# A change to a kernel

A Trainium2 kernel in raw Bass. Each change is traced through the code before it is run; then its result is given, and at the end why.

## The inputs

From the reference program:

~~~python
D_MODEL = 1024
BATCH = 1
SEQ = 512
DEPTH = 2
N_MIXERS = 2
N_MLA_LAYERS = (DEPTH + 1) // 2
N_SGU_LAYERS = DEPTH // 2
MLA_HEADS = 8
QK_NOPE_DIM = 128
QK_ROPE_DIM = 64
QK_HEAD_DIM = QK_NOPE_DIM + QK_ROPE_DIM
V_HEAD_DIM = 128
Q_LORA_RANK = 256
KV_LORA_RANK = 128
ROPE_THETA = 10000.0
Q_BLOCK = 128
SGU_CHUNK = 128
SGU_WIDTH = 2 * D_MODEL
SGU_GROUPS = 8
SGU_GROUP_DIM = SGU_WIDTH // SGU_GROUPS
FFN_HIDDEN = 4 * D_MODEL
NORM_EPS = 1e-6
LN_EPS = 1e-5
_first_inputs = first_inputs
_narrow_inputs = first_inputs
DEPTH_2 = 4
CTX_LEN = 256
GRID_W = 64
N_MIXERS_2 = 3
N_CONV_LAYERS = (DEPTH_2 + 2) // N_MIXERS_2
N_RWKV_LAYERS = (DEPTH_2 + 1) // N_MIXERS_2
N_ATTN_LAYERS = DEPTH_2 // N_MIXERS_2
CONV_WIDTH = 31
RWKV_HEAD = 64
RWKV_HEADS = D_MODEL // RWKV_HEAD
DECAY_LORA = 64
ICLR_LORA = 64
ATTN_HEAD = 128
ATTN_Q_HEADS = D_MODEL // 64
ATTN_KV_HEADS = ATTN_Q_HEADS // 2
ATTN_GROUP = ATTN_Q_HEADS // ATTN_KV_HEADS
ATTN_QW = ATTN_Q_HEADS * ATTN_HEAD
def setup_inputs(seed=0):
    out = dict(first_inputs(seed))
    for name, value in second_inputs(seed + 1).items():
        if name != "x":
            out[name + "_2"] = value
    return out
def setup_inputs(seed=0):
    import zlib
    import numpy as np
    out = dict(_drawn_inputs(seed))
    spreads = {}
    factors = {'ctx_2': 42.965,
     'c_ctx_2': 22.281,
     'norm_g_2': 8.0,
     'mod_b_2': 8.0,
     'conv_db_2': 8.0,
     'conv_ln_g_2': 8.0,
     'conv_ln_b_2': 8.0,
     'rwkv_w1_2': 64.0,
     'rwkv_w2_2': 64.0,
     'rwkv_a0_2': 8.0,
     'rwkv_a1_2': 8.0,
     'rwkv_a2_2': 8.0,
     'rwkv_k_k_2': 41.72,
     'rwkv_k_a_2': 6.772,
     'rwkv_ln_g_2': 64.0,
     'rwkv_ln_b_2': 64.0,
     'attn_q_g_2': 64.0,
     'attn_k_g_2': 64.0,
     'final_g_2': 8.131,
     'rwkv_w0_2': 8.0,
     'attn_w_in_2': 6.738,
     'attn_w_out_2': 6.753}
    for name, (base, spread) in spreads.items():
        noise = np.random.default_rng([zlib.crc32(name.encode()), seed]).standard_normal(out[name].shape)
        drawn = base * np.exp(spread * noise) if base else spread * noise
        out[name] = jnp.asarray(drawn.astype(out[name].dtype))
    for name, factor in factors.items():
        out[name] = (out[name] * factor).astype(out[name].dtype)
    return out
~~~

## The kernel

This version passes the check below. Parts that the changes do not touch are left out, as marked.

~~~python
from contextlib import ExitStack, contextmanager
import concourse.bass as bass
import numpy as np
from concourse import mybir
P = 128
D = 1024
KD = D // P
SEQ, CTX = 512, 256
ALL = CTX + SEQ
QB = SEQ // P
KB = ALL // P
HALO = 15
# ... lines 13 to 66 left out
        self.name, self.chunks, self.width, self.tiles, self.free = name, chunks, width, tiles, free
# ... lines 68 to 80 left out
    for name, chunks, width, tiles, free in STAGES:
# ... lines 82 to 96 left out
CONSTS = [("ident", 128), ("ones", 128), ("headones", 128), ("swap128", 128), ("swap64", 128), ("causal", 128),
# ... lines 98 to 110 left out
def constants():
# ... lines 112 to 116 left out
    put("ones", np.ones((P, P)))
# ... lines 118 to 136 left out
    before = [i < j, i > j]
# ... lines 138 to 148 left out
class Order:
# ... lines 150 to 156 left out
    def wait(self):
        if self.last is None:
# ... lines 159 to 174 left out
def build(nc, t):
    S = plan()
# ... lines 177 to 180 left out
    with ExitStack() as ctx:
# ... lines 182 to 188 left out
        hn = sb("hn", [P, KD, ALL])
# ... lines 190 to 216 left out
        ident, ones, headones = C("ident"), C("ones"), C("headones")
        lin_ps = pb("lin_ps", [P, 2, 1024])
        sum_ps = pb("sum_ps", [P, 1024])
        out_ps = pb("out_ps", [P, 2, 512])
        SEGS = {ALL: [(0, CTX), (CTX, SEQ)], SEQ: [(CTX, SEQ)]}
        def lt(buf, width):
            return lin_ps[:, buf, 1024 - width:1024]
        def last_cols(v, width):
            return v[:, ALL - width:ALL]
# ... lines 226 to 233 left out
        lin_ev = sem("lin_ev")
# ... lines 235 to 237 left out
        h_ready = sem("h_ready")
# ... lines 239 to 253 left out
        glu_ready, conv_y, conv_sq, conv_s = sem("glu_ready"), sem("conv_y"), sem("conv_sq"), sem("conv_s")
        conv_n, conv_c, conv_l, conv_b, conv_out = sem("conv_n"), sem("conv_c"), sem("conv_l"), sem("conv_b"), sem("conv_out")
# ... lines 256 to 295 left out
        mturn_ps = [sum_ps[:, 0:512], sum_ps[:, 512:1024]]
# ... lines 297 to 315 left out
        up_in = [hn[:, 0:4, CTX:ALL], hn[:, 4:8, CTX:ALL]]
        up_b = [dict(b11=up_in[0][:, :, lo_t], b12=up_in[0][:, :, hi_t], b21=up_in[1][:, :, lo_t], b22=up_in[1][:, :, hi_t],
                     t1=hn[:, 0:4, 0:CTX], t2=hn[:, 4:8, 0:CTX], t3=up_in[0][:, :, hi_t], t4=at(20480, 4, HALF))]
        down_t2 = hn.rearrange("p a b -> p (a b)")[:, 0:4096].rearrange("p (a b) -> p a b", a=16)
# ... lines 320 to 325 left out
        def late_square(n):
# ... lines 327 to 329 left out
            return hn.rearrange("p a b -> p (a b)")[:, lo:lo + SEQ]
# ... lines 331 to 342 left out
        SHIFT = {0: 0, CTX: CTX + HALO}
        SPAN = HALO + ALL
        GLU = 4
        cy, cg = at(0, KD, ALL), at(6144, KD, ALL)
        ypad = at(12288, KD, SPAN + 2 * HALO)
# ... lines 348 to 350 left out
        def tap_weights(t):
            v, u = (xs, t) if t < 16 else (hn, t - 16)
# ... lines 353 to 355 left out
        HAT = {0: 1, CTX: CTX + 3}
        staging = at(18464, 4, ALL)
        w_up2, twa = at(0, 2048), at(2048, 2, ALL)
        lora_ps = [lin_ps[:, 0, :], lin_ps[:, 1, :], sum_ps[:, :]]
# ... lines 360 to 366 left out
        fK = [[v[:, 7, :, :], at((25904, 26720)[b], NCH, CHUNK)] for b, v in enumerate(feats)]
# ... lines 368 to 387 left out
        lerps = [hn, lerp1]
# ... lines 389 to 401 left out
        ez_ps = sum_ps[:, 0:512].rearrange("p (u t) -> p u t", u=UN)
        x_ps, u_ps, m_ps = [by_dir(sum_ps[:, 512 + 128 * i:640 + 128 * i]) for i in range(3)]
# ... lines 404 to 433 left out
        TASK = {n: i for i, n in enumerate(["ks", "kc", "q0", "q1", "sks", "skc", "vs", "sq0", "vc", "sq1", "g0", "va", "g1", "vb"])}
# ... lines 435 to 440 left out
        NI = {n: i for i, n in enumerate(["mla", "ffn0", "sgu", "ffn1", "first", "c0", "rw", "at", "c1", "last"])}
# ... lines 442 to 449 left out
        def _(sp):
            sp.dma_start(con[:, :], t["consts"]).then_inc(in_ready, 16)
            sp.dma_start(vec[:, :], t["vectors"]).then_inc(in_ready, 16)
            sp.dma_start(xs[:, :, CTX:ALL], t["xT"].rearrange("(k p) n -> p k n", p=P)).then_inc(in_ready, 16)
# ... lines 454 to 456 left out
            for name in names:
                if name in Q:
# ... lines 459 to 485 left out
                    if name == "down1":
                        sp.wait_ge(res_ready, 16)
                        sp.dma_start(xs[:, :, 0:CTX], t["ctxT"].rearrange("(k p) n -> p k n", p=P)).then_inc(ctx_in, 16)
# ... lines 489 to 492 left out
                def raws(j):
                    pace = 15 * j - 20
                    for n, (to, a) in enumerate([(k_, 1), (ws[0], 4), (ws[1], 5), (wa[0], 6), (wa[1], 7), (r_, 0)]):
# ... lines 496 to 558 left out
                src = t["w_" + name.replace("_ab", "_in").replace("_g", "_in") if name[:4] == "conv" else "w_" + name]
                def load(r, u, free):
                    if not (isinstance(free, int) and free == 0):
                        sp.wait_ge(lin_mm, free)
                    if name[:4] == "conv" and name[6:] == "ab":
                        w = src[ds(2 * r + u, 1), :, :].rearrange("a p (k n) -> p (a k) n", k=KD)[:, :, 0:256]
                        to = ring[:, s.slot(u), 0:s.width].rearrange("p (k n) -> p k n", k=KD)
                    elif name[:4] == "conv" and name[6:] == "g":
# ... lines 567 to 594 left out
                        for u in range(2):
                            load(r, u, s.tile0 + s.free[u] + (r - 1) * s.tiles)
                for u in range(min(s.chunks, 2)):
                    prev[s.slot(u)] = s.tile(s.rounds - 1, s.free[u])
                if name == "sgu_u":
                    sp.wait_ge(chunk_mm, Q["down0"].chunk1)
                    sp.dma_start(wsT[:, :, :], t["wspT"].rearrange("g s t -> s g t")).then_inc(sgu_in, 16)
                    sp.dma_start(sbs.rearrange("p g t -> p (g t)"), t["bsp"].to_broadcast([P, 1024])).then_inc(sgu_in, 16)
                    sp.dma_start(sgb[:, 0, :], t["sgu_g"].to_broadcast([P, 2048])).then_inc(sgu_in, 16)
                    sp.dma_start(sgb[:, 1, :], t["sgu_b"].to_broadcast([P, 2048])).then_inc(sgu_in, 16)
            sp.wait_ge(h_ready, 80)
            sp.dma_start(t["out"].rearrange("(k p) n -> p k n", p=P), xs[:, :, CTX:ALL]).then_inc(out_sem, 16)
            sp.wait_ge(out_sem, 16)
        @block.tensor
        def _(pe):
            def mm(out, lhsT, rhs, start, stop):
                return pe.matmul(out, lhsT, rhs, start=start, stop=stop)
            pe.wait_ge(in_ready, 16 * LOADS)
            def full_h(k, c0, cw):
                return hn[:, k, c0:c0 + cw]
            def seq_only(v):
                return lambda k, c0, cw: v[:, k, c0 - CTX:c0 - CTX + cw]
            def linear(name, KT, cols, rhs, width=SEQ, wait=None, midway=None):
                s = S[name]
                with rounds(pe, s.rounds) as r:
                    for u in range(2):
                        w = ring[:, s.slot(u), 0:KT * cols].rearrange("p (k n) -> p k n", k=KT)
                        by_tile = name[:4] == "conv" and name[6:] == "g"
                        wt = ring[:, s.slot(u), :].rearrange("p (a k n) -> p a k n", a=4, k=KD)
                        pe.wait_ge(full[s.slot(u)], s.full(r, u))
                        if u == 0 and name in ("sgu_u", "conv0_ab"):
                            pe.wait_ge(bank_ev, 4 * Q["down0" if name == "sgu_u" else "down1"].pair1)
                        if by_tile:
                            pe.wait_ge(gate_full[u], 48 * (1 if name[4] == "0" else 2))
                        for n in range(cols // P):
                            tt = u * (cols // P) + n
                            pe.wait_ge(lin_ev, s.tile(r, tt) - 1)
                            for k in range(KT):
                                if tt == 0:
                                    pe.wait_ge(wait[0], wait[1] - KT + k + 1)
                                for c0, cw in SEGS[width]:
                                    m = mm(lin_ps[:, s.buf(tt), 256 + c0:256 + c0 + cw],
# ... lines 637 to 644 stand in the diff
                            for n in range(4):
                                for v in range(2):
                                    m = mm(mod_ps[:, ds(8 * q + 2 * n + v, 1)], macc[:, v, n * P:(n + 1) * P], ones[:, 0:1], True, True)
                            m.then_inc(mod_mm, 1)
            def norm_sums(nrm, width, src=full_h):
                i = NI[nrm]
                blocks = [0, KD - 1] if nrm in PARTS else range(KD)
                for k in blocks:
                    pe.wait_ge(sq_ready, 8 * i + k + 1)
                    if nrm in PARTS and k == 0:
                        pe.wait_ge(part_sum, PARTS.index(nrm) + 1)
                    for c0, cw in SEGS[width]:
                        m = mm(sum_ps[:, 256 + c0:256 + c0 + cw], ones, src(k, c0, cw), k == 0, k == KD - 1)
                m.then_inc(sum_mm, 1)
            norm_sums("mla", SEQ)
            s = S["dkv"]
            w = ring[:, s.slot(0), 0:KD * 448].rearrange("p (k n) -> p k n", k=KD)
            pe.wait_ge(full[s.slot(0)], s.full(0, 0))
            pe.wait_ge(h_ready, 8)
            for n in range(4):
                if n >= 2:
                    pe.wait_ge(lin_ev, n - 1)
                m_ = P if n < 3 else 64
                for k in range(KD):
                    m = mm(lin_ps[0:m_, n % 2, 512:1024], w[:, k, n * P:n * P + m_], hn[:, k, CTX:ALL], k == 0, k == KD - 1)
                m.then_inc(lin_mm, 1)
            pe.wait_ge(lat_sq, 3)
            for n in range(2):
                m = mm(sum_ps[:, 512:1024], ones, latsq[:, n, :], n == 0, n == 1)
            m = mm(sum_ps[:, 0:512], ones, latsq[:, 2, :], True, True)
            m.then_inc(lat_sum, 1)
            pe.wait_ge(lin_ev, 4)
            mm(lin_ps[:, 0, 512:1024], C("swap64", 64), kr[0:64, :], True, True).then_inc(lin_mm, 1)
            s = S["mla"]
            def bank(h, name):
                n = mtask_no(h, name)
                pe.wait_ge(mp_ev, max(n - 1, 0))
                return mtask_ps[n % 2]
            def project_q(h):
                w = ring[:, s.slot(h), 0:640]
                pe.wait_ge(full[s.slot(h)], s.full(h // 2, h % 2))
                to = bank(h, "qr")
                for k in range(2):
                    m = mm(to[0:64, :], w[:, k * 192 + P:k * 192 + 192], cq[:, k, :], k == 0, k == 1)
                m.then_inc(mp_mm, 1)
                to = bank(h, "qn")
                for k in range(2):
                    m = mm(to, w[:, k * 192:k * 192 + P], cq[:, k, :], k == 0, k == 1)
                m.then_inc(mp_mm, 1)
            def swap_q_project_k(h):
                pe.wait_ge(mp_ev, mtask_no(h, "qr") + 1)
                mm(bank(h, "sw"), C("swap64", 64), mqr[0:64, h % 2, :], True, True).then_inc(mp_mm, 1)
                mm(bank(h, "kn"), ring[:, s.slot(h), 384:512], ckv[:, :], True, True).then_inc(mp_mm, 1)
            def project_v(h):
                to = bank(h, "v")
                for b in range(QB):
                    m = mm(to[:, b * P:(b + 1) * P], ckv[:, b * P:(b + 1) * P], ring[:, s.slot(h), 512:640], True, True)
                m.then_inc(mp_mm, 1)
            def mla_scores(U):
# ... lines 704 to 710 left out
                mm(to, mqn[:, h % 2, q * P:(q + 1) * P], mkn[:, h % 2, 0:n], True, False)
                mm(to, mqr[0:64, h % 2, q * P:(q + 1) * P], kr[0:64, 0:n], False, True).then_inc(ms_mm, 1)
# ... lines 713 to 718 left out
            def mla_weigh(h):
# ... lines 720 to 722 left out
                for b in range(QB):
                    m = mm(out_ps[:, h % 2, b * P:SEQ], mv[:, h % 2, b, :], mprobT[h % 2][:, b, b * P:SEQ], b == 0, b == QB - 1)
# ... lines 725 to 747 left out
            linear("mla_out", KD, 512, seq_only(mla_o), wait=(mh_ev, 8))
            def late_sums(nrm):
                i = NI[nrm]
                pe.wait_ge(part_sum, PARTS.index(nrm) + 1)
                mm(sum_ps[:, 512:1024], ones, late_square(0), True, False)
                pe.wait_ge(sq_ready, 8 * i + KD - 1)
                mm(sum_ps[:, 512:1024], ones, late_square(KD - 2), False, False)
                pe.wait_ge(sq_ready, 8 * i + KD)
                mm(sum_ps[:, 512:1024], ones, late_square(KD - 1), False, True).then_inc(sum_mm, 1)
            def mod_sums(q, acc):
                pe.wait_ge(mod_acc, q + 1)
                for n in range(4):
                    for v in range(2):
                        m = mm(mod_ps[:, 8 * q + 2 * n + v:8 * q + 2 * n + v + 1], acc[:, v, n * P:(n + 1) * P], ones[:, 0:1], True, True)
                m.then_inc(mod_mm, 1)
            def product(name, p, c, to, first, fresh, A, rhs, last=None, ks=range(4)):
# ... lines 764 to 768 left out
                for k in ks:
                    m = mm(to, w[:, k, :], rhs[:, k, :], first and fresh and k == 0, c == b.per - 1 and k == 3 and last is not None)
                if last is not None:
# ... lines 772 to 801 left out
            def ffn(i, nrm):
                up, down = Q[f"up{i}"], Q[f"down{i}"]
                pe.wait_ge(lin_ev, S[RES[nrm]].tile1)
                def up_need(c, t):
                    if t:
                        pe.wait_ge(t_ready, 20 * i + t)
                    else:
                        pe.wait_ge(h_ready, 8 * (NI[nrm] + 1))
# ... lines 810 to 814 left out
                for p in range(up.pairs):
                    pair_products(f"up{i}", p, 0, up_b, up_need)
                    if p == 3:
                        norm_sums(nrm, SEQ, seq_only(fsq[i]))
                    if p in UP_MOD_SUMS:
                        q = UP_MOD_SUMS.index(p)
                        mod_sums(MOD_UP[i] + q, up_macc[q % 2])
                for p in range(down.pairs):
                    for c in range(down.per):
                        pair_products(f"down{i}", p, c, down_b, down_need)
            ffn(0, "ffn0")
            late_sums("sgu")
            linear("sgu_u", KD, 512, full_h, wait=(h_ready, 8 * (NI["sgu"] + 1)))
            s = S["sgu_v"]
            with rounds(pe, s.rounds) as r:
                for u in range(2):
                    w = ring[:, s.slot(u), :].rearrange("p (k n) -> p k n", k=KD)
                    pe.wait_ge(full[s.slot(u)], s.full(r, u))
                    for b in range(QB):
                        pe.wait_ge(lin_ev, s.tile(r, 4 * u + b) - 1)
                        for k in range(KD):
                            m = mm(lt(s.buf(b), SEQ), hn[:, k, CTX + b * P:CTX + (b + 1) * P], w[:, k, :], k == 0, k == KD - 1)
                        m.then_inc(lin_mm, 1)
                    q = MOD_BESIDE["sgu_v"] + 2 * r + u
                    pe.wait_ge(mod_acc, q + 1)
                    for n in range(4):
                        for v in range(2):
                            m = mm(mod_ps[:, ds(8 * q + 2 * n + v, 1)], macc[:, v, n * P:(n + 1) * P], ones[:, 0:1], True, True)
                    m.then_inc(mod_mm, 1)
            s = S["sgu_mix"]
            pe.wait_ge(sgu_n, QB)
            for n in range(16):
                pe.wait_ge(lin_ev, s.tile(0, n) - 1)
                for b in range(QB):
                    m = mm(lin_ps[:, s.buf(n), 512 + b * P:512 + (b + 1) * P], sv[:, b, n * P:(n + 1) * P],
                           wsT[:, n // 2, :], True, True)
                m.then_inc(lin_mm, 1)
            linear("sgu_out", 16, 256, seq_only(su), wait=(sgu_u, 16))
            ffn(1, "ffn1")
            late_sums("first")
            def tap_products():
                pe.wait_ge(diag_ready, TAPS)
                pe.wait_ge(glu_ready, 16)
                lo = SHIFT[CTX]
                for t_ in range(TAPS):
# ... lines 860 to 877 stand in the diff
            for m_, (name, _) in enumerate(LERPS[:4]):
                linear(name, KD, 512, full_cols(lerps[m_ % 2]), ALL, wait=(lerp_ready, 8 * (m_ + 1)))
            s = S["lora"]
            w = ring[:, s.slot(0), 0:2048].rearrange("p (k n) -> p k n", k=KD)
            pe.wait_ge(full[s.slot(0)], s.full(0, 0))
            for n in range(2):
                pe.wait_ge(lerp_ready, 8 * (5 + n))
                pe.wait_ge(lin_ev, s.tile(0, n) - 1)
                for k in range(KD):
                    for c0, cw in SEGS[ALL]:
                        m = mm(lin_ps[:, s.buf(n), 256 + c0:256 + c0 + cw], w[:, k, n * P:(n + 1) * P],
                               lerps[n][:, k, c0:c0 + cw], k == 0, k == KD - 1)
                m.then_inc(lin_mm, 1)
            def lora_up(j):
                s = S["lora"]
                if j == 0:
                    pe.wait_ge(full[s.slot(1)], s.full(0, 1))
                    pe.wait_ge(lin_ev, s.tile(0, 2))
                for q in range(4):
                    m_, rows = 4 * j + q, slice(64 * (q % 2), 64 * (q % 2) + 64)
                    if m_ >= 3:
                        pe.wait_ge(lin_ev, s.tile(0, m_ - 1) + 1)
                    for c0, cw in SEGS[ALL]:
                        m = mm(lora_ps[m_ % 3][:, 256 + c0:256 + c0 + cw],
                               w_up2[rows, 1024 * (q // 2) + P * j:1024 * (q // 2) + P * j + P],
                               twa[rows, q // 2, c0:c0 + cw], True, True)
                    m.then_inc(lin_mm, 1)
            def heads(out, lhsT, rhs, start=True, stop=True):
                for h in HALVES:
                    m = mm(out[h], lhsT[h], rhs[h], start, stop)
                return m
            def crossed(out, lhsT, rhs, start=True, stop=True):
                for n, h in enumerate(HALVES):
                    m = mm(out[HALVES[1 - n]], lhsT[h], rhs[h], start, stop)
                return m
            turn = C("twice")
            pe.wait_ge(in_ready, 16 * (LOADS + 2))
            def key_sums(j):
                pe.wait_ge(kk_sq, j + 1)
                if j:
                    pe.wait_ge(b_ev, 2 * j)
                for n in range(6):
                    m = mm(pair_ps[:, 2 * n:2 * n + 2], bon[:, n * P:(n + 1) * P], headones[:, 0:P:64], True, True)
                m.then_inc(kk_mm, 1)
            def key_spread(j, part):
# ... lines 923 to 926 left out
                for n in range(4 * part, 4 + 2 * part):
                    lo = P * (n - 4 * part)
                    for h, rows in enumerate(HALVES):
                        m = mm(pair_ps[rows, lo:lo + P], kn[:, 1, 2 * n + h:2 * n + h + 1].to_broadcast([P, CHUNK]), ident, True, True)
                m.then_inc(kk_bc, 1)
            def bonus_sums(j):
# ... lines 933 to 937 left out
                mm(spare_ps, headones, bon[:, 0:512], True, True).then_inc(b_mm, 1)
                mm(pair_ps[:, 0:256], headones, bon[:, 512:768], True, True).then_inc(b_mm, 1)
            def values(j, part):
# ... lines 941 to 946 left out
                for n, i in enumerate(range(8) if part == 0 else range(8, NCH)):
                    m = heads(pair_ps[:, CHUNK * n:CHUNK * (n + 1)], v[:, i, :], turn)
                m.then_inc(v_mm, 1)
            def turn_out(j, part):
# ... lines 951 to 960 left out
                y = chunked(hn[:, j, :])
                for n, i in enumerate(range(8) if part == 0 else range(8, NCH)):
# ... lines 963 to 1169 left out
            linear("rw_out", KD, 512, full_h, ALL, wait=(y_done, KD))
            norm_sums("at", ALL, full_cols(atsq))
            s = S["attn"]
            pe.wait_ge(h_ready, 8 * (NI["at"] + 1))
# ... lines 1174 to 1178 left out
            def project(r, name, half):
                seq, of_v = name != "kc" and name != "vc", name[0] in "vg"
                c0, cw = (CTX, SEQ) if seq else (0, CTX)
# ... lines 1182 to 1188 left out
                for k in range(0 if half != 1 else 4, KD if half != 0 else 4):
                    m = mm(to[:, 0:cw], w[:, k, col:col + P], hn[:, k, c0:c0 + cw], k == 0, k == KD - 1)
                if half != 0:
                    m.then_inc(pj_mm, 1)
            def square_sum(r, name, n, v):
                pe.wait_ge(pj_sq, 4 * r + n)
                to = take_bank(r, name)
                mm(to[:, 0:v.shape[1]], ones, v, True, True).then_inc(pj_mm, 1)
            def turn_v(r, name, of, blocks):
                pe.wait_ge(pj_ev, task_no(r, of) + 1)
                to = take_bank(r, name)
                for n, b in enumerate(blocks):
                    m = pe.transpose(to[:, n * P:(n + 1) * P], avT[:, b * P:(b + 1) * P], ident)
                m.then_inc(pj_mm, 1)
            def fill(r, i, part):
# ... lines 1204 to 1217 left out
                if i == 4 and part == 0:
                    square_sum(r, "sks", 2, aksq[:, CTX:ALL])
                    square_sum(r, "skc", 2, aksq[:, 0:CTX])
# ... lines 1221 to 1236 left out
            def scores(U):
# ... lines 1238 to 1245 left out
                for c0, cw in SEGS[ALL]:
                    m = mm(lin_ps[:, score_buf(U), 256 + c0:256 + c0 + cw], aq[r % 2][:, a, q * P:(q + 1) * P], ak[r % 2][:, c0:c0 + cw], True, True)
                m.then_inc(sc_mm, 1)
            def turn(U):
                pe.wait_ge(sc_p, U + 1)
                pe.wait_ge(pt_ev, U)
                for b in range(KB):
                    m = pe.transpose(sum_ps[:, 256 + b * P:256 + (b + 1) * P], probs[U % 2][:, b * P:(b + 1) * P], ident)
                m.then_inc(pt_mm, 1)
            def weigh(h):
# ... lines 1256 to 1258 left out
                for b in range(KB):
                    m = mm(out_ps[:, h % 2, :], av[h // 2 % 2][:, b, :], probsT[h % 2][:, b, :], b == 0, b == KB - 1)
# ... lines 1261 to 1279 left out
            linear("attn_out", 16, 256, seq_only(att_o), wait=(hd_ev, HEADS))
            conv(1, "c1", SEQ)
            norm_sums("last", SEQ)
        @block.scalar
        def _(act):
# ... lines 1285 to 1287 left out
            def f(out, in_, func, **kw):
                return nc.scalar.activation(out, in_, func, **kw)
            def squares(nrm, width, dst=hn):
                for k in range(KD):
                    if nrm in RES:
                        act.wait_ge(lin_ev, S[RES[nrm]].tile0 + k + 1)
                    elif nrm == "c0":
                        act.wait_ge(h_ready, 8 * NI["c0"])
                        act.wait_ge(ctx_in, 16)
                    f(last_cols(dst[:, k, :], width), last_cols(xs[:, k, :], width), ACT.Square).then_inc(sq_ready, 1)
            def root(nrm, width):
                act.wait_ge(sum_mm, NI[nrm] + 1)
                f(last_cols(std, width), sum_ps[:, 1024 - width:1024], ACT.Sqrt, bias=scal(0), scale=1.0 / D).then_inc(std_ready, 1)
# ... lines 1301 to 1319 left out
            for n in range(3):
                f(latsq[:, n, :], dst[n], ACT.Square).then_inc(lat_sq, 1)
# ... lines 1322 to 1324 left out
            f(latr[:, 0, :], sum_ps[:, 512:1024], ACT.Sqrt, bias=scal(0), scale=1.0 / 256).then_inc(lat_std, 1)
            f(latr[:, 1, :], sum_ps[:, 0:512], ACT.Sqrt, bias=scal(0), scale=1.0 / 128).then_inc(lat_std, 1)
# ... lines 1327 to 1368 left out
            def ffn(i, nrm):
                for k in range(KD):
                    act.wait_ge(lin_ev, S[RES[nrm]].tile0 + k + 1)
                    f(fsq[i][:, k, :], xs[:, k, CTX:ALL], ACT.Square).then_inc(sq_ready, 1)
# ... lines 1373 to 1378 left out
                def squared(p):
# ... lines 1380 to 1383 left out
                    for n, k in enumerate((2 * p + 1, 2 * p)):
                        act.wait_ge(act_link, o.last[1] - 1 + n)
                        f(hid[:, k, :], hid[:, k, :], ACT.Square).then_inc(hid_ready, 1)
                for p in range(up.pairs):
# ... lines 1388 to 1390 left out
                    if p == 5:
                        act.wait_ge(sum_mm, NI[nrm] + 1)
                        f(last_cols(std, SEQ), sum_ps[:, 512:1024], ACT.Identity, bias=scal(0), scale=1.0 / D).then_inc(std_ready, 1)
                squared(up.pairs - 1)
                def late_squares(p):
                    for n, k in enumerate((2 * p + 1, 2 * p)):
                        act.wait_ge(res_ready, 8 * i + 2 * p + n + 1)
                        if p == 2:
                            act.wait_ge(mod_mm, MOD_UP[i] + 7)
                        if p == 3:
                            act.wait_ge(chunk_mm, down.chunk1)
                        f(late_square(2 * p + n), xs[:, k, CTX:ALL], ACT.Square).then_inc(sq_ready, 1)
                for p in range(down.pairs):
                    if p:
                        late_squares(p - 1)
                    take_p1(down.pair0 + p)
                late_squares(down.pairs - 1)
            f(cs[:, :, :], cs[:, :, :], ACT.Silu).then_inc(mod_c, 1)
            ffn(0, "ffn0")
            root("sgu", SEQ)
            tiles("sgu_u", 8, lambda s, r, n: f(row(su, 8 * r + n), lt(s.buf(n), SEQ), ACT.Gelu))
            tiles("sgu_v", 8, lambda s, r, n: f(sv[:, n % 4, ds(1024 * r + 512 * (n // 4), 512)], lt(s.buf(n), SEQ), ACT.Gelu))
            for b in range(QB):
                act.wait_ge(sgu_s, b + 1)
                f(smv[:, b, 2:3], smv[:, b, 1:2], ACT.Sqrt, bias=scal(1)).then_inc(sgu_vr, 1)
            ffn(1, "ffn1")
            root("first", SEQ)
            def shift_h(layer, nrm, width, dst):
                for k in range(KD):
                    act.wait_ge(h_mid, 8 * layer + k + 1)
                    for c0, cw in SEGS[width]:
                        v = 1 if c0 == 0 else 0
                        m = f(dst(k, c0, cw), dst(k, c0, cw), ACT.Identity, bias=modv[:, layer, k, v:v + 1])
                    m.then_inc(h_ready, 1)
            def conv(layer, i, nrm, width):
                root(nrm, width)
                shift_h(layer, nrm, width, full_cols(hn))
                s = S[f"conv{i}_ab"]
                takes_over(f"conv{i}_ab")
                for k in range(KD):
                    if k >= GLU:
                        act.wait_ge(glu_ready, 8 * i + k - GLU + 1)
                    for n, (dst_, fn_) in enumerate([(csb, ACT.Sigmoid), (cab, ACT.Copy)]):
# ... lines 1434 to 1442 stand in the diff
                act.wait_ge(conv_s, 2 * i + 1)
                f(last_cols(cmean, width), sum_ps[:, 1024 - width:1024], ACT.Copy, scale=1.0 / D).then_inc(conv_n, 1)
# ... lines 1445 to 1452 stand in the diff
                      bias=V("conv_ln_b_2", 8 * i + k)).then_inc(conv_b, 1)
            squares("c0", ALL)
            conv(0, 0, "c0", ALL)
            squares("rw", ALL)
            root("rw", ALL)
            shift_h(1, "rw", ALL, lambda k, c0, cw: hpad[:, k, HAT[c0]:HAT[c0] + cw])
            n_st = [0]
            def stage(name, tile, func, **kw):
                b, turn = n_st[0] % 4, n_st[0] // 4
                n_st[0] += 1
                s = S[name]
                if turn > KD:
                    act.wait_ge(rated[b], 16 * (turn - KD))
                else:
                    act.wait_ge(stored[b], 16 * turn)
                act.wait_ge(lin_mm, s.tile(0, tile) + 1)
                ps = lora_ps[(tile - 2) % 3][:, 256:1024] if name == "lora" else lt(s.buf(tile), ALL)
                f(staging[:, b, :], ps, func, **kw).then_inc(lin_ev, 1)
            takes_over("rw_r")
            for name, func in (("rw_r", ACT.Copy), ("rw_k", ACT.Copy), ("rw_v", ACT.Copy), ("rw_g", ACT.Silu)):
                for k in range(KD):
                    stage(name, k, func)
            s = S["lora"]
            act.wait_ge(lerp_ready, 48)
            for n, func in enumerate((ACT.Tanh, ACT.Copy)):
                act.wait_ge(lin_mm, s.tile(0, n) + 1)
                f(twa[:, n, :], lt(s.buf(n), ALL), func).then_inc(lin_ev, 1)
            def lora_rates(j):
                for q in range(4):
                    stage("lora", 2 + 4 * j + q, ACT.Sigmoid, bias=V(("rwkv_w0_2", "rwkv_a0_2")[q // 2], 8 * (q % 2) + j))
            def copy(dst, src):
                return f(dst, src, ACT.Copy)
            def key_squares(j):
                act.wait_ge(raw_in[0], 16 * (j + 1))
                act.wait_ge(feat_ready, j)
                act.wait_ge(b_mm, 2 * j)
                f(bon, k_, ACT.Square, scale=par[:, j, 0:1]).then_inc(kk_sq, 1)
            def key_gains(j, d):
                act.wait_ge(raw_in[3 + d], 16 * (j + 1))
                act.wait_ge(feat_ready, j)
                f(kd[d], wa[d], ACT.Identity, scale=par[:, j, 1:2], bias=pder[:, 0, j:j + 1]).then_inc(ka_ready, 1)
            def read_gains(j):
# ... lines 1495 to 1544 left out
            def out_squares(j):
                act.wait_ge(gn_c, j + 1)
                f(chunked(hn[:, j, :]), oacc, ACT.Square).then_inc(gn_sq, 1)
# ... lines 1548 to 1550 left out
            def out_affine(j, part):
                act.wait_ge(y_mm, 2 * j + part + 1)
                lo, n = (0, 512) if part == 0 else (512, 256)
                f(hn[:, j, lo:lo + n], pair_ps[:, 0:n], ACT.Identity, scale=par[:, j, 3:4], bias=par[:, j, 4:5]).then_inc(y_act, 1)
# ... lines 1555 to 1628 left out
            shift_h(2, "at", ALL, full_cols(hn))
# ... lines 1630 to 1635 left out
            def square_copy(r, name, sq, raw):
                ps = task(r, name)[:, 0:raw.shape[1]]
                f(sq, ps, ACT.Square).then_inc(pj_sq, 1)
# ... lines 1639 to 1644 left out
            def evict(r, i, part):
# ... lines 1646 to 1648 left out
                if i == 0 and part == 1:
                    square_copy(r, "ks", aksq[:, CTX:ALL], ak[b][:, CTX:ALL])
                if i == 1 and part == 0:
                    square_copy(r, "kc", aksq[:, 0:CTX], ak[b][:, 0:CTX])
# ... lines 1653 to 1656 left out
                if i == 4 and part == 0:
                    mean_root(r, "sks", akstd[:, CTX:ALL])
                    mean_root(r, "skc", akstd[:, 0:CTX])
                if i == 4 and part == 1:
                    take(r, "vs", avT[:, CTX:ALL], ACT.Copy)
                if i == 5 and part == 0:
                    mean_root(r, "sq0", astd[:, 0, :])
                    take(r, "vc", avT[:, 0:CTX], ACT.Copy)
# ... lines 1665 to 1678 left out
            def take_turned(U):
# ... lines 1680 to 1682 left out
                f(probsT[h % 2][:, :, q * P:(q + 1) * P], sum_ps[:, 256:1024].rearrange("p (b t) -> p b t", b=KB), ACT.Copy).then_inc(pt_ev, 1)
# ... lines 1684 to 1698 left out
            conv(3, 1, "c1", SEQ)
# ... lines 1700 to 1702 left out
        def _(dve):
# ... lines 1704 to 1707 left out
            def rd(width, ready, value):
                dve.wait_ge(ready, value)
                o(nc.vector.reciprocal(last_cols(rstd, width), last_cols(std, width)))
                o.wait()
            def norm(nrm, width, gain, dst, done):
                rd(width, std_ready, NI[nrm] + 1)
# ... lines 1714 to 1734 left out
            def residual(name, per, width=SEQ, layer=None, scaled=False, gain=None):
                s = S[name]
                dve.wait_ge(lin_ev, s.tile0)
                with rounds(dve, s.rounds, beside(name, per if scaled else 0)) as r:
                    for n in range(per):
# ... lines 1740 to 1743 left out
                        if layer is None:
                            x = xs[:, ds(k, 1), CTX:ALL].rearrange("p a b -> p (a b)")
                            if scaled:
                                by = last_cols(std, SEQ)
                                dve.wait_ge(lin_ev, s.tile(r, n))
                                o(nc.vector.tensor_tensor(by, lt(s.buf(n), SEQ), last_cols(rstd, SEQ), ALU.mult))
# ... lines 1750 to 1760 left out
                        if gain is not None:
                            dve.wait_ge(lin_ev, s.tile(r, n) + 1)
                            h = hn[:, ds(k, 1), CTX:ALL].rearrange("p a b -> p (a b)")
                            g = vec[:, ds(VCOL["norm_ffn"] + 8 * gain + k, 1)]
                            nc.vector.tensor_scalar(h, x, g, None, ALU.mult).then_inc(h_ready, 1)
# ... lines 1766 to 1787 left out
            norm("mla", SEQ, lambda k, c0: V("norm_mix", k), full_cols(hn), h_ready)
# ... lines 1789 to 1896 left out
            def ffn(i, nrm):
                up, down = Q[f"up{i}"], Q[f"down{i}"]
                dve.wait_ge(h_ready, 8 * (NI[nrm] + 1))
# ... lines 1900 to 1918 left out
                rd(SEQ, std_ready, NI[nrm] + 1)
                by = last_cols(rstd, SEQ).rearrange("p (a b) -> p a b", a=2)
                for p in range(down.pairs):
# ... lines 1922 to 1928 left out
                    for n, k in enumerate((2 * p + 1, 2 * p)):
                        x = xs[:, k, CTX:ALL].rearrange("p (a b) -> p a b", a=2)
# ... lines 1931 to 1935 left out
            norm("sgu", SEQ, lambda k, c0: V("norm_mix", 8 + k), full_cols(hn), h_ready)
# ... lines 1937 to 1974 left out
            norm("first", SEQ, lambda k, c0: V("final_norm", k), full_cols(xs), h_ready)
# ... lines 1976 to 1983 left out
            def conv(layer, i, nrm, width):
                norm(nrm, width, lambda k, c0: modg[:, layer, k, (1 if c0 == 0 else 0):(2 if c0 == 0 else 1)], full_cols(hn), h_mid)
                s = S[f"conv{i}_ab"]
                for z in (0, HALO + CTX, HALO + SPAN):
                    o(nc.vector.memset(ypad[:, :, z:z + HALO], 0.0))
# ... lines 1989 to 1991 left out
                lo = 0 if width == ALL else SHIFT[CTX]
                def gated(k):
                    dve.wait_ge(lin_ev, s.tile(0, 2 * k + 1) + 1)
                    for c0, cw in SEGS[width]:
                        p0 = HALO + SHIFT[c0]
                        m = nc.vector.tensor_tensor(ypad[:, k, p0:p0 + cw], csb[:, k % GLU, c0:c0 + cw], cab[:, k % GLU, c0:c0 + cw], ALU.mult)
                    o(m, gl)
                def tap(k, t):
                    w = V("conv_dw_2", TAPS * (8 * i + k) + t)
                    x, y = ypad[:, k, lo + t:SPAN + t], yacc[:, k % 2, lo:SPAN]
# ... lines 2002 to 2008 left out
                    else:
                        for c0, cw in SEGS[width]:
                            z = SHIFT[c0]
                            m = stt(cy[:, k, c0:c0 + cw], ypad[:, k, z + t:z + t + cw], w, yacc[:, k % 2, z:z + cw], ALU.mult, ALU.add)
                        o(m, done)
                NEXT = {(0, 14): 2, (0, 24): 3, (1, 4): 4, (1, 15): 5, (1, 26): 6, (2, 2 if i else 6): 7}
                def halved(k):
                    n1 = TAPS // 2 + 1
                    ya, yb = yacc[:, 0, lo:SPAN], yacc[:, 1, lo:SPAN]
                    def x(t_):
                        return ypad[:, k, lo + t_:SPAN + t_], V("conv_dw_2", TAPS * (8 * i + k) + t_)
# ... lines 2020 to 2028 left out
                    o(nc.vector.tensor_tensor(cy[:, k, CTX:ALL], ya, yb, ALU.add), done)
# ... lines 2030 to 2043 left out
                for k in range(KD):
                    nc.vector.tensor_tensor(last_cols(cy[:, k, :], width), last_cols(cy[:, k, :], width), last_cols(cmean, width),
                                            ALU.subtract).then_inc(conv_c, 1)
                rd(width, conv_n, 2 * i + 2)
                for k in range(KD):
                    c_ = last_cols(cy[:, k, :], width)
                    stt(c_, c_, V("conv_ln_g_2", 8 * i + k), last_cols(rstd, width), ALU.mult, ALU.mult).then_inc(conv_l, 1)
                for k in range(KD):
                    c_ = last_cols(cy[:, k, :], width)
                    dve.wait_ge(conv_b, 8 * i + k + 1)
                    nc.vector.tensor_tensor(c_, c_, last_cols(cg[:, k, :], width), ALU.mult).then_inc(conv_out, 1)
                residual(f"conv{i}_out", 8, width, layer)
            conv(0, 0, "c0", ALL)
            for c0 in (0, HAT[0] + CTX, HAT[CTX] - 1, HPW - 1):
# ... lines 2058 to 2061 left out
            for k in range(KD):
                dve.wait_ge(h_ready, 8 * NI["rw"] + k + 1)
# ... lines 2064 to 2072 left out
            for m_, (name, mu) in enumerate(LERPS):
# ... lines 2074 to 2080 left out
            tt = nc.vector.tensor_tensor
# ... lines 2082 to 2105 left out
            def bonus_values(j, part):
# ... lines 2107 to 2110 left out
                tt(bv[j % 2][:, lo:lo + n], (spare_ps, pair_ps[:, 0:n])[part], wv[:, lo:lo + n], ALU.mult).then_inc(b_ev, 1)
# ... lines 2112 to 2125 left out
            def masked(dst, half, n, mask):
                by = by_dir(mask).unsqueeze(1).to_broadcast([P, 2, 2, CHUNK])
                tt(half_group(dst, half), gram_part(n), by, ALU.mult).then_inc(gram_dve, 1)
# ... lines 2129 to 2135 left out
            def chain_m(G, c):
# ... lines 2137 to 2144 left out
                tt(mst[(pos + 1) % 2], m_ps, dec, ALU.mult).then_inc(m_ready, 1)
            def take_o(G):
# ... lines 2147 to 2149 left out
                if G % 3 == 0:
# ... lines 2151 to 2153 left out
                    m = tt(head, head, flat[:, 256:512], ALU.add)
                elif G % 3 == 1:
                    m = nc.vector.tensor_copy(tail, flat)
                else:
                    dve.wait_ge(o_ev, G)
                    m = tt(tail, tail, flat, ALU.add)
# ... lines 2160 to 2165 left out
            def out_center(j):
                o.wait()
                tt(oacc, oacc, gst[:, 0, :].unsqueeze(2).to_broadcast([P, NCH, CHUNK]), ALU.add).then_inc(gn_c, 1)
            def out_variance(j):
                dve.wait_ge(gn_sq, j + 1)
                nc.vector.tensor_reduce(gst[:, 1, :], chunked(hn[:, j, :]), AXX, ALU.add).then_inc(gn_var, 1)
            def out_scaled(j):
# ... lines 2173 to 2175 left out
                o(tt(chunked(hn[:, j, :]), oacc, gst[:, 3, :].unsqueeze(2).to_broadcast([P, NCH, CHUNK]), ALU.mult), sg["ob"])
            def out_bonus(j):
                dve.wait_ge(y_act, 2 * j + 2)
                dve.wait_ge(b_ev, 2 * j + 2)
                o(tt(hn[:, j, :], hn[:, j, :], bv[j % 2], ALU.add))
            def out_gated(j):
                dve.wait_ge(gate_in, 16 * (j + 1))
                o.wait()
                tt(hn[:, j, :], hn[:, j, :], wg, ALU.mult).then_inc(y_done, 1)
# ... lines 2185 to 2261 left out
            norm("at", ALL, lambda k, c0: modg[:, 2, k, (1 if c0 == 0 else 0):(2 if c0 == 0 else 1)], full_cols(hn), h_mid)
# ... lines 2263 to 2274 left out
            def rotated(r, n):
# ... lines 2276 to 2278 left out
                rotate(x[:, CTX:ALL] if n == 0 else x, asw[:, n, :], C("rope_cos"), C("rope_sin"), turned)
# ... lines 2280 to 2320 left out
            conv(3, 1, "c1", SEQ)
            norm("last", SEQ, lambda k, c0: V("final_g_2", k), full_cols(xs), h_ready)
        @block.gpsimd
        def _(pool):
# ... lines 2325 to 2327 left out
            def weight_sums(name):
                b = Q[name]
                tt = nc.gpsimd.tensor_tensor
                for n in range(b.chunk0, b.chunk1):
# ... lines 2332 to 2340 left out
                    o(tt(s1, a21, a22, ALU.add), block)
                    o(tt(s3, a11, a21, ALU.subtract), block)
                    pool.wait_ge(sums_ready, 4 * n + 1)
                    o(tt(s2, s1, a11, ALU.subtract), block)
                    pool.wait_ge(sums_ready, 4 * n + 3)
                    o(tt(s4, a12, s2, ALU.subtract), block)
            def partial_sum(nrm, width, dst):
                i = NI[nrm]
                for k in range(1, KD - 1):
# ... lines 2350 to 2352 left out
                    a = last_cols(dst[:, 0, :], width)
                    o(nc.gpsimd.tensor_tensor(a, a, last_cols(dst[:, k, :], width), ALU.add), partial if k == KD - 2 else None)
            def late_sum(nrm):
                for n in range(1, KD - 2):
                    pool.wait_ge(sq_ready, 8 * NI[nrm] + n + 1)
# ... lines 2358 to 2366 left out
            partial_sum("rw", ALL, hn)
            pool.wait_ge(h_ready, 8 * (NI["rw"] + 1))
# ... lines 2369 to 2372 left out
            order = [(a, k, S[name].tile(0, k)) for a, name in enumerate(("rw_r", "rw_k", "rw_v", "rw_g")) for k in range(KD)]
            for a, k, tile in order:
# ... lines 2375 to 2380 left out
            tt = nc.gpsimd.tensor_tensor
            wait = o.wait
            before, after = (0, 1), (1, 0)
            for j in range(KD):
# ... lines 2385 to 2390 left out
                for d in range(2):
                    pool.wait_ge(ka_ready, 5 * j + d + 1)
                    wait()
                    o(tt(kd[d], kd[d], k_, ALU.mult))
                    pool.wait_ge(dec_ready, 4 * j + 2 * d + 2)
                    wait()
                    o(tt(fK[b][d], chunked(kd[d]), chunked(pinv[d]), ALU.mult))
                wait()
                o(tt(kd[0], kd[0], kd[1], ALU.add))
                pool.wait_ge(ka_ready, 5 * j + 5)
                wait()
                o(tt(bon, bon, kd[0], ALU.mult), sg["bon"])
                pool.wait_ge(kk_n, 4 * j + 4)
                for d in range(2):
                    wait()
                    o(tt(wa[d], wa[d], kkp, ALU.mult))
                    wait()
                    o(tt(fB[b][d], chunked(wa[d]), chunked(pinv[d]), ALU.mult))
                for d in range(2):
                    lo = before[d]
                    wait()
                    o(tt(fA[b][d], chunked(nkk), dcy[d][:, :, lo:lo + CHUNK], ALU.mult), sg["feat"] if d else None)
                for d in range(2):
                    lo = after[d]
                    wait()
                    o(tt(fR[b][d], chunked(r_), dcy[d][:, :, lo:lo + CHUNK], ALU.mult), sg["read"] if d else None)
            partial_sum("at", ALL, atsq)
            for r in range(KD):
                for n, x in enumerate([ak[r % 2][:, CTX:ALL], aq[r % 2][:, 0, :], aq[r % 2][:, 1, :]]):
# ... lines 2420 to 2426 left out
            partial_sum("c1", SEQ, hn)
            partial_sum("last", SEQ, hn)
# ... lines 2429 to 2492 left out
~~~

## The check

Each version is built for the chip and then run in the instruction-level simulator with its race detector on. The run must end, and the outputs must be finite and agree with the reference within bounds. A version can fail by a data race, a semaphore race, a deadlock, NaN or inf, wrong values, a read of memory that it has not written, or a refusal by the build. The simulator fills memory that was never written with NaN and refuses most reads of bytes that still belong to an earlier tile.

## Change 1, to the kernel above

~~~diff
--- before.py
+++ after.py
@@ -637,8 +637,8 @@
                                            wt[:, n, k, :] if by_tile else w[:, k, n * P:(n + 1) * P],
                                            rhs(k, c0, cw), k == 0, k == KT - 1)
                             m.then_inc(lin_mm, 1)
-                            if midway is not None and tt == 1:
-                                midway()
+                            if midway is not None and tt in midway:
+                                midway[tt]()
                         if name in MOD_BESIDE:
                             q = MOD_BESIDE[name] + 2 * r + u
                             pe.wait_ge(mod_acc, q + 1)
@@ -860,18 +860,23 @@
                     m = mm(out_ps[:, 1, :], tap_weights(t_), ypad[:, KD - 1, lo + t_:SPAN + t_], t_ == 0, t_ == TAPS - 1)
                 m.then_inc(tap_mm, 1)
             def conv(i, nrm, width):
-                norm_sums(nrm, width)
-                linear(f"conv{i}_ab", KD, 256, full_h, width, wait=(h_ready, 8 * (NI[nrm] + 1)))
-                linear(f"conv{i}_g", KD, 512, full_h, width, wait=(h_ready, 8 * (NI[nrm] + 1)), midway=tap_products if i else None)
-                for part in range(2):
-                    for k in range(KD):
-                        if part == 0 and i and k == KD - 1:
+                def stats(part):
+                    order = [0, 1, 2, 3, 4, 5, 7, 6] if i and part == 0 else range(KD)
+                    for n, k in enumerate(order):
+                        if i and part == 0 and k == 7:
                             pe.wait_ge(tap_y, 1)
                         else:
                             pe.wait_ge((conv_y, conv_sq)[part], 8 * i + k + 1)
                         for c0, cw in SEGS[width]:
-                            m = mm(sum_ps[:, 256 + c0:256 + c0 + cw], ones, (cy, hn)[part][:, k, c0:c0 + cw], k == 0, k == KD - 1)
+                            m = mm(sum_ps[:, 256 + c0:256 + c0 + cw], ones, (cy, hn)[part][:, k, c0:c0 + cw], n == 0, n == KD - 1)
                     m.then_inc(conv_s, 1)
+                norm_sums(nrm, width)
+                linear(f"conv{i}_ab", KD, 256, full_h, width, wait=(h_ready, 8 * (NI[nrm] + 1)))
+                linear(f"conv{i}_g", KD, 512, full_h, width, wait=(h_ready, 8 * (NI[nrm] + 1)),
+                       midway={1: tap_products, 5: lambda: stats(0), 6: lambda: stats(1)} if i else None)
+                if i == 0:
+                    stats(0)
+                    stats(1)
                 linear(f"conv{i}_out", KD, 512, lambda k, c0, cw: cy[:, k, c0:c0 + cw], width, wait=(conv_out, 8 * (i + 1)))
             conv(0, "c0", ALL)
             norm_sums("rw", ALL)
@@ -1434,9 +1439,11 @@
                         act.wait_ge(lin_mm, s.tile(0, 2 * k + n) + 1)
                         f(last_cols(dst_[:, k % GLU, :], width), lt(s.buf(2 * k + n), width), fn_).then_inc(lin_ev, 1)
                 s = S[f"conv{i}_g"]
-                for k in range(KD):
+                def gate(k):
                     act.wait_ge(lin_mm, s.tile(0, k) + 1)
                     f(last_cols(cg[:, k, :], width), lt(s.buf(k), width), ACT.Silu).then_inc(lin_ev, 1)
+                for k in range(6 if i else KD):
+                    gate(k)
                     if i and k == 1:
                         act.wait_ge(tap_mm, 1)
                         f(last_cols(cy[:, KD - 1, :], width), out_ps[:, 1, :], ACT.Identity, bias=V("conv_db_2", 2 * KD - 1)).then_inc(tap_y, 1)
@@ -1445,8 +1452,12 @@
                 for k in range(KD):
                     act.wait_ge(conv_c, 8 * i + k + 1)
                     f(last_cols(hn[:, k, :], width), last_cols(cy[:, k, :], width), ACT.Square).then_inc(conv_sq, 1)
+                if i:
+                    gate(6)
                 act.wait_ge(conv_s, 2 * i + 2)
                 f(last_cols(std, width), sum_ps[:, 1024 - width:1024], ACT.Sqrt, bias=scal(1), scale=1.0 / D).then_inc(conv_n, 1)
+                if i:
+                    gate(7)
                 for k in range(KD):
                     act.wait_ge(conv_l, 8 * i + k + 1)
                     f(last_cols(cy[:, k, :], width), last_cols(cy[:, k, :], width), ACT.Silu,
~~~

### Trace

1. The hunks, in order.
 - `linear`: `midway` becomes a dict keyed by tile number, called after that tile's `lin_mm` increment.
 - PE `conv`: the sum loop becomes `stats(part)`. For i=1, `stats(0)` runs after tile 5 of `conv1_g` and `stats(1)` after tile 6, using `sum_ps`, `conv_y`, `conv_sq`, `tap_y` and `conv_s`. The block order of part 0 becomes 0-5, 7, 6. For i=0 both run after the linear.
 - ACT `conv`: the gate eviction becomes `gate(k)`; for i=1 only k=0..5 run first.
 - ACT: `gate(6)` moves behind the squares and `gate(7)` behind the square root.

2. Tile numbers. `conv1_g` is called with `KD, 512`, so `cols // P` is 4 and `tt = u * 4 + n` runs 0..7 over two ring slots. ACT's old loop over eight `s.tile(0, k)` agrees with one round. Keys 1, 5 and 6 are therefore each hit once. For i=0, `midway` is `None` and the test short-circuits. The dict for i=1 holds callables taking no argument. No trouble here.

3. Accumulation flags in `stats`. With order 0,1,2,3,4,5,7,6, `n == 0` gives start on block 0 and `n == KD - 1` gives stop on block 6. For part 1, n equals k. For SEQ there is one segment, so each part writes `sum_ps[:, 512:1024]`, one bank of 2 KiB, with a single group open. The linear writes `lin_ps`, a different tensor. The start flag clears only the bank it writes, so interleaving with `conv1_g` tiles leaves those sums alone.

4. Waits of part 0. At k=7, `pe.wait_ge(tap_y, 1)`; at k=6, `conv_y` at 8+7=15, the same threshold as before. `tap_y` is raised by ACT after `gate(1)` and `tap_mm`; `tap_mm` comes from `tap_products` after tile 1. PE reaches `stats(0)` after tile 5, so `tap_products` is behind it in queue order. Tile 3 needs `lin_ev` at `tile(3)-1`, that is, tiles up to 1 evicted, which ACT gives before its `tap_mm` wait. This closes.

5. Question: can the new interleaving deadlock? PE: tile 5, `stats(0)` raises `conv_s` to 2i+1=3. ACT: gates 0..5 done, waits `conv_s` 3, writes `cmean`, raises `conv_n`. DVE subtracts and raises `conv_c`; ACT squares and raises `conv_sq`. PE meanwhile issues tile 6, which needs tile 4 evicted: `gate(4)` did that. PE then waits in `stats(1)` for `conv_sq` 9..16, from the squares, which precede `gate(6)` on ACT. ACT runs `gate(6)` on tile 6's `lin_mm`, then waits `conv_s` 4, which `stats(1)` raises. PE issues tile 7, which needs tile 5 evicted: `gate(5)` did that. ACT runs the root, then `gate(7)`. There is no cycle in the printed lines; the DVE lines 2030-2043 are left out.

6. Question: does the output product see `cg[:, 7, :]` complete? ACT issues `gate(7)` before the Silu loop that raises `conv_b`, and DVE waits `conv_b` at 8i+k+1 before multiplying `cy` by `cg`. The Trainium skill states that ScalarE's queue is strict FIFO. The last gate therefore precedes every `conv_b` increment on that queue. This closes.

7. Who owns `hn` while `conv1_g` runs? The call is `linear(f"conv{i}_g", KD, 512, full_h, ...)`, and `full_h` returns `hn[:, k, c0:c0 + cw]`. With width SEQ that is columns 256..767 of all eight blocks, read by every tile, tiles 6 and 7 included. The `wait` on `h_ready` is only taken at tt==0.

8. Who writes `hn` in that interval? ACT: `f(last_cols(hn[:, k, :], width), last_cols(cy[:, k, :], width), ACT.Square).then_inc(conv_sq, 1)`. For SEQ `last_cols` is columns 256..767, exactly the bytes of step 7. Its only printed wait is `conv_c` at 8i+k+1.

9. Before the change, the chain behind `conv_c` was `conv_n`, `conv_s` 2i+1, and on PE the part 0 sums came after the whole linear. PE's matmuls complete in program order by the Trainium skill, so `conv_s` at 3 implied that all eight tiles had read `hn`. That was the ordering between the readers and the squares.

10. After the change `conv_s` reaches 3 from the end of `stats(0)`, which precedes tile 6. From there the chain `cmean`, subtract, square says nothing about tile 6. Middle trip: PE runs tile 6, k=0..7, reading `hn[:, k, 256:768]`; ACT for k=0 waits `conv_c` 9 and overwrites `hn[:, 0, 256:768]`. Does ACT hold a wait on tile 6 here? `gate(6)`, with its `lin_mm` at `tile(0, 6) + 1`, stands after the square loop, so no. ACT's last `lin_mm` wait before the squares is for tile 5. PE in turn waits only `lin_ev` for tile 6. Nothing orders the two accesses.

11. Tile 7: PE has passed `stats(1)`, which waited for `conv_sq` up to 16. All eight `hn` blocks now hold the squares of the centred convolution. Tile 7's matmuls therefore multiply the gate weights by squares instead of the modulated input. That access is ordered, but the data are wrong on every schedule, and `cg[:, 7, :]` reaches the output through `conv1_out`.

12. Could the squares have a separate destination? The printed line names `hn`, `stats(1)` reads `(cy, hn)[part]`, and no aliasing is needed. Layer 0 keeps both sums after its linear and is untouched.

13. Ranking. The tile 6 reads against the ACT squares are an unordered pair on identical SBUF bytes, which the race detector meets during the second convolution, before any output is compared. The wrong tile 7 values would come after that and would show only in the comparison. A data race is the forecast, with wrong values as the second possibility if the detector should judge by actual overlap.

Verdict before the run: it fails with a data race (chance of passing: 3 in 100).

### Result

The version failed with a data race.

~~~text
RaceCondition: Single-core race (core 0)
WRITE(hn) without proper synchronization with prior op READ(hn) which is PE instruction #16388, but this WRITE is only synchronized with PE instructions through #16387.
Prior Instruction I-19845 :  PE Matmult wait:S[lin_ev]>=204 out=[dt.float32@lin_ps_set+1536:[[2048, 128], [1, 512]]] in=[dt.float32@hn_set+256:[[6144, 128], [1, 512]], dt.float32@ring_set+2048:[[8192, 128], [1, 128]]] start_tensor_calc=True stop_tensor_calc=False tile_size=(128, 128) tile_position=(0, 0) 
Current Instruction I-23369 : ACT Activation wait:S[conv_c]>=9 out=[dt.float32@hn_set+256:[[6144, 128], [1, 512]]] in=[dt.float32@arena_set+256:[[28000, 128], [1, 512]], 0, 1, 0] func=ActivationFunctionType.Square  update:S[conv_sq]++1
~~~

## Trying a fix

Steps 7 to 11 found this fault: the message's PE Matmult #16388 reads `hn_set+256`, and ACT's `ACT.Square`, waiting only `conv_c` >= 9, overwrites it, synchronized through #16387 only. The repair must keep `hn` intact through tile 7; layer 1's squares need another destination, and `ypad` is spent after the taps.

~~~diff
--- before.py
+++ after.py
@@ -869,5 +869,5 @@
                             pe.wait_ge((conv_y, conv_sq)[part], 8 * i + k + 1)
                         for c0, cw in SEGS[width]:
-                            m = mm(sum_ps[:, 256 + c0:256 + c0 + cw], ones, (cy, hn)[part][:, k, c0:c0 + cw], n == 0, n == KD - 1)
+                            m = mm(sum_ps[:, 256 + c0:256 + c0 + cw], ones, (cy, ypad if i else hn)[part][:, k, c0:c0 + cw], n == 0, n == KD - 1)
                     m.then_inc(conv_s, 1)
                 norm_sums(nrm, width)
@@ -1452,5 +1452,5 @@
                 for k in range(KD):
                     act.wait_ge(conv_c, 8 * i + k + 1)
-                    f(last_cols(hn[:, k, :], width), last_cols(cy[:, k, :], width), ACT.Square).then_inc(conv_sq, 1)
+                    f(last_cols((ypad if i else hn)[:, k, :], width), last_cols(cy[:, k, :], width), ACT.Square).then_inc(conv_sq, 1)
                 if i:
                     gate(6)
~~~

Tiles 6 and 7 keep the modulated input in `hn`. `ypad` starts at 12288, where `cg` ends, and its rows of 813 hold columns 256 to 767. ACT has waited `tap_mm` for PE's reads of it, and `conv_c` follows the taps on DVE. `conv_sq` orders the sums. The risks are a left-out user of that arena range and a hidden cycle or race in lines 2030 to 2043; both look small beside the closed ordering. Chance of passing: 86 in 100.

The patched version passed the check.

The run confirms that the squares and their sums can use `ypad`, and that the moved sums and gates then end and agree with the reference; it was not run on a chip. The patch cures the fault, adds no wait and keeps the whole interleaving. What it gives up is the reuse of `hn`: the second convolution now needs `ypad` until `stats(1)`. That nothing else uses that range then is a guess at left-out lines, which the pass supports. The two edits were tested together only.

## Why change 1 failed

The deciding rule is the message's: a write must be ordered after the earlier read of the same bytes. Before the change two things protected `hn`. ACT's eight gates waited for every tile of `conv1_g` ahead of the squares, and the sums followed the whole linear on PE.

A chip would be harmed. `stats(1)` waits for all eight squares before tile 7, so tile 7 multiplies squares on every schedule, by the code. Whether tile 6 is also hit depends on timing.

The trace in hindsight. Step 10 decided it: no `lin_mm` wait on tile 6 remains before the squares, and PE's `conv_s` increment precedes tile 6. Steps 8 and 11 hold as well.

Step 9 names only the PE order; ACT's eight gate waits before the squares were a second protection. The DVE wait on `conv_n` that steps 5 and 9 use is in left-out lines. For the ordering in step 9, ACT's own `conv_s` wait, in queue order ahead of the squares, carries the argument without it. The deadlock argument of step 5 still rests on those lines, as that step says of its gap; the patched version, which keeps the interleaving, ran to its end.

Step 12 asks about a separate destination and leaves it open; the patched version supplies one. Step 13's doubt about which fault is met first is settled: the race stopped the run. Step 11's wrong tile 7 follows from the code but was not run to an output. The patched version does not have it, since its squares in the second convolution no longer touch `hn`.

To carry over. When a reduction is moved into the middle of a matmul loop, check whether any later step of that reduction overwrites the operand that the remaining tiles still read, and whether the waits that used to follow the last tile were moved behind that write.
